# A change to a kernel

A Trainium2 kernel in Tile. Each change is traced through the code before it is run; then its result is given, and at the end why.

## The inputs

From the reference program:

~~~python
D_MODEL = 1024
BATCH = 1
SEQ = 1024
DEPTH = 2
GRID_W = 64
CTX_LEN = 256
N_EVEN = (DEPTH + 1) // 2
N_ODD = DEPTH // 2
D_FF = -(-8 * D_MODEL // (3 * 256)) * 256
RMS_EPS = 1e-6
FOURIER_CH = D_MODEL // 2
FOURIER_GROUPS = 4
FOURIER_GDIM = FOURIER_CH // FOURIER_GROUPS
HY_CH = D_MODEL - FOURIER_CH
HY_ORDER = 2
HY_SHORT = 3
HY_BANDS = 16
HY_EMB = 1 + 2 * HY_BANDS
HY_FILTER_HID = 64
HY_FAST_DECAY = 0.3
HY_SLOW_DECAY = 1.5
HY_DECAY_TARGET = 1e-2
AB_IN = FOURIER_CH + (HY_ORDER + 1) * HY_CH
NA_HEADS = 16
NA_HEAD_DIM = D_MODEL // NA_HEADS
NA_KH_MAX = 8
NA_KW = 16
NA_QCOLS = NA_KW
NA_KCOLS = 2 * NA_KW
kernel_name = "hybrid_fnet_hyena_natten_dit"
_drawn_inputs = setup_inputs
def setup_inputs(seed: int = 0) -> dict:
    key = jax.random.key(seed)
    ks = jax.random.split(key, 26)
    D = D_MODEL
    def nrm(k, shape, s):
        return jax.random.normal(k, shape, jnp.float32) * s
    return {
        "x": nrm(ks[0], (BATCH, SEQ, D), 1.0),
        "c": nrm(ks[1], (BATCH, D), 1.0),
        "ctx": nrm(ks[2], (BATCH, CTX_LEN, D), 1.0),
        "c_ctx": nrm(ks[3], (D,), 1.0),
        "ada_w": nrm(ks[4], (DEPTH, D, 6 * D), 0.5 * D ** -0.5),
        "ada_b": nrm(ks[5], (DEPTH, 6 * D), 0.02),
        "norm1_g": 1.0 + nrm(ks[6], (DEPTH, D), 0.02),
        "norm2_g": 1.0 + nrm(ks[7], (DEPTH, D), 0.02),
        "ffn_w_gate": nrm(ks[8], (DEPTH, D, D_FF), D ** -0.5),
        "ffn_w_up": nrm(ks[9], (DEPTH, D, D_FF), D ** -0.5),
        "ffn_w_down": nrm(ks[10], (DEPTH, D_FF, D), D_FF ** -0.5),
        "ab_w_in": nrm(ks[11], (N_EVEN, D, AB_IN), D ** -0.5),
        "ab_w_out": nrm(ks[12], (N_EVEN, FOURIER_CH + HY_CH, D), D ** -0.5),
        "hy_conv_w": nrm(ks[13], (N_EVEN, HY_SHORT, (HY_ORDER + 1) * HY_CH), HY_SHORT ** -0.5),
        "hy_conv_b": nrm(ks[14], (N_EVEN, (HY_ORDER + 1) * HY_CH), 0.02),
        "hy_f_w1": nrm(ks[15], (N_EVEN, HY_EMB, HY_FILTER_HID), HY_EMB ** -0.5),
        "hy_f_b1": nrm(ks[16], (N_EVEN, HY_FILTER_HID), 0.02),
        "hy_f_freq": 1.0 + nrm(ks[17], (N_EVEN, HY_FILTER_HID), 0.02),
        "hy_f_w2": nrm(ks[18], (N_EVEN, HY_FILTER_HID, HY_FILTER_HID), HY_FILTER_HID ** -0.5),
        "hy_f_b2": nrm(ks[19], (N_EVEN, HY_FILTER_HID), 0.02),
        "hy_f_w3": nrm(ks[20], (N_EVEN, HY_FILTER_HID, 2 * HY_ORDER * HY_CH), HY_FILTER_HID ** -0.5),
        "hy_bias": nrm(ks[21], (N_EVEN, HY_ORDER, HY_CH), 0.5),
        "na_w_qkv": nrm(ks[22], (N_ODD, D, 3 * D), D ** -0.5),
        "na_w_out": nrm(ks[23], (N_ODD, D, D), D ** -0.5),
        "na_rpb": nrm(ks[24], (N_ODD, NA_HEADS, 2 * NA_KH_MAX - 1, 2 * NA_KW - 1), 0.1),
        "final_g": 1.0 + nrm(ks[25], (D,), 0.02),
    }
def setup_inputs(seed=0):
    import zlib
    import numpy as np
    out = dict(_drawn_inputs(seed))
    spreads = {}
    factors = {'norm1_g': 8.0,
     'norm2_g': 6.653,
     'hy_conv_b': 8.0,
     'hy_f_w1': 3.333,
     'hy_f_b1': 8.0,
     'hy_f_freq': 8.0,
     'hy_f_w2': 2.947,
     'hy_f_b2': 8.0,
     'hy_f_w3': 3.165,
     'na_rpb': 8.0,
     'final_g': 2.813}
    for name, (base, spread) in spreads.items():
        noise = np.random.default_rng([zlib.crc32(name.encode()), seed]).standard_normal(out[name].shape)
        drawn = base * np.exp(spread * noise) if base else spread * noise
        out[name] = __import__('jax').numpy.asarray(drawn.astype(out[name].dtype))
    for name, factor in factors.items():
        out[name] = (out[name] * factor).astype(out[name].dtype)
    return out
~~~

## The kernel

This version passes the check below. Parts that the changes do not touch are left out, as marked.

~~~python
import math
from contextlib import ExitStack, nullcontext
import numpy as np
import concourse.bass as bass
import concourse.tile as tile
from concourse import mybir
from concourse.masks import make_identity
F32 = mybir.dt.float32
F32R = mybir.dt.float32r
F16 = mybir.dt.float16
AF = mybir.ActivationFunctionType
ALU = mybir.AluOpType
AX = mybir.AxisListType.X
MUL, ADD, SUB, MAX, MIN = ALU.mult, ALU.add, ALU.subtract, ALU.max, ALU.min
P = 128
D = 1024
KB = D // P
# ... lines 18 to 46 left out
def _blk(m):
    kk, n = m.shape
    return m.reshape(kk // P, P, n).transpose(1, 0, 2)
def hyena_consts(L):
    f = np.float32
    H = L // 2
    nb = H // P
# ... lines 54 to 69 left out
    wa = win[ia].reshape(nb, P, HC)
    wb = win[ib].reshape(nb, P, HC)
# ... lines 72 to 96 left out
    def fwd(mats, by_freq):
        out = np.zeros((4, nb, P, 2, nb, P), np.float16)
        for i, m in enumerate(mats):
            for j, part in enumerate(_parts16(m)):
                b = part.reshape(nb, P, nb, P)
                out[i, :, :, j] = b.transpose(2, 1, 0, 3) if by_freq else b
        return out.reshape(4, nb, P, 2 * nb * P)
# ... lines 104 to 116 left out
    for i, m in enumerate(ff):
        for j, part in enumerate(_parts16(m.reshape(nb, P, 2, H // 2))):
# ... lines 119 to 121 left out
    out["ff"] = fold.reshape(4, 2, P, 2 * H)
# ... lines 123 to 131 left out
    for e in (0, 1):
        for j, part in enumerate(_parts16(vf[2 * e][:Q])):
            vfe[:, :, e, j] = part.reshape(nq, P, nb, P).transpose(2, 1, 0, 3)
        for j, part in enumerate(_parts16(vi[2 * e][:, :Q])):
            vie[e, :, :, j] = part.reshape(nb, P, Q)
        i, swap = (1, True) if e == 0 else (3, False)
        for j, part in enumerate(_parts16(halves(vf[i], swap))):
            vfo[:, :, e, j] = part.reshape(nb, P, nb, P).transpose(2, 1, 0, 3)
        for j, part in enumerate(_parts16(halves(vi[i].T, swap).T)):
            vio[:, e, :, :, j] = part.reshape(nb, P, 2, Q).transpose(2, 0, 1, 3)
    vie = vie.reshape(2, 2, nq, P, 2, Q).transpose(1, 3, 0, 2, 4, 5)
    vio = vio[:, ::-1].transpose(0, 3, 1, 2, 4, 5)
    out.update(vfe=vfe.reshape(nb, P, 2 * H), vfo=vfo.reshape(nb, P, 4 * H),
               vke=vie.reshape(2, P, 4 * H), vko=vio.reshape(2, P, 8 * H))
    for k, v in (("vje", vie), ("vjo", vio)):
        out[k] = v.reshape(v.shape[:-1] + (2, P)).transpose(5, 0, 1, 2, 3, 4, 6).reshape(2, 2, P, -1)
# ... lines 148 to 150 left out
    nb = H // P
# ... lines 152 to 156 left out
def make_consts():
# ... lines 158 to 170 left out
    for i, m in enumerate((c, s)):
        for j, part in enumerate(_hilo(m)):
            fc[i, :, j] = part.reshape(4, P, 512)
# ... lines 174 to 216 left out
class Builder:
# ... lines 218 to 226 left out
        self.pko = ent(tc.tile_pool(name="pk", bufs=4))
        self.pw = ent(tc.tile_pool(name="pw", bufs=2))
        self.pp = ent(tc.tile_pool(name="pp", bufs=6, space=bass.MemoryType.PSUM))
        self.pq = ent(tc.tile_pool(name="pq", bufs=2, space=bass.MemoryType.PSUM))
# ... lines 231 to 234 left out
        self.held = False
# ... lines 236 to 254 left out
        self.tk = (getattr(self, "tk", 0) + 1) % 8
# ... lines 256 to 259 left out
        return self.pko.tile([P, w], dt, tag="tk", name=self.nm("tk"))
    def PS(self):
        self.pk = (self.pk + 1) % self.banks
        return self.PQ() if self.pk >= 6 else self.pp.tile([P, 512], F32, tag="ps", name=self.nm("ps"))
    def PP(self):
        return self.pp.tile([P, 512], F32, tag="ps", name=self.nm("ps"))
    def PQ(self):
        return self.pq.tile([P, 512], F32, tag="pq", name=self.nm("pq"))
    def W(self, tag, name, dt=F32, w=1024):
        return self.pw.tile([P, w], dt, tag=tag, name=self.nm(name), bufs=4 if tag == "ws" else 2)
    def C(self, w, dt=F32, p=P):
        return self.cp.tile([p, w], dt, name=self.nm("c"), tag=self.nm("ct"))
    def DR(self, shape):
        return self.dr.tile(shape, F32, name=self.nm("d"), tag=self.nm("dt"))
    def ld(self, out, in_):
        self.last_ld = self.nc.sync.dma_start(out, in_).ins
# ... lines 276 to 280 left out
        if self.taps is not None and name in self.taps:
# ... lines 282 to 284 left out
    def mm(self, o, l, r, st, sp):
        self.last_mm = self.nc.tensor.matmul(o, l, r, start=st, stop=sp).ins
# ... lines 287 to 291 left out
    def pair2(self, tags=("wh", "wl")):
        return [self.W(g, n, F32R) for g, n in zip(tags, ("wh", "wl"))]
    def shifted(self, tag, name, w=1024):
        return self.W(tag, name, F32R, SLOT)[:, SHIFT:SHIFT + w]
    def pair1(self):
        return self.shifted("wh", "wh"), self.shifted("wl", "wl")
    def pair3(self):
        self.p3 = (self.p3 + 1) % 4
        tags = ("ws", "ws") if self.p3 % 2 == 0 else ("wh", "wl")
        return [self.shifted(g, n) for g, n in zip(tags, ("wh", "wl"))]
    def weights(self, src, w=1024, cut=False, keep=None, wide=False, load=None, sums=None):
        st = self.S4() if wide else self.W("ws", "ws")
# ... lines 304 to 307 left out
        (load or self.ld)(st.rearrange("p (n k) -> p n k", n=cut) if cut else st[:, :w], src)
# ... lines 309 to 312 left out
    def mat(self, w, dt=F32R):
        self.mk ^= 1
        return self.W(("wh", "wl")[self.mk], "mat", dt, w)
    def cmat(self, w, src, view=None, small=False, shift=False):
# ... lines 317 to 321 left out
        st = self.W("ws", "cs", F16, w)
# ... lines 323 to 330 left out
    def cmat2(self, src, shift=False):
        st = self.W("ws", "cs", F16, 2048)
        self.ld(st, src)
        out = []
        for j in (0, 1):
# ... lines 336 to 341 left out
            out.append(m)
        return out
    def cast(self, w, src):
        self.mj = (self.mj + 1) % 4
        m = self.W(("wh", "ws", "wl", "ws")[self.mj], "mat", F32R, w)
# ... lines 347 to 357 left out
    def lin(self, wh, wl, off, ks, x, pcs, view=lambda x: x):
        acc = {pc: self.PS() for pc in pcs}
        n = len(ks)
        for i, kb in enumerate(ks):
            sl = slice(off + i * P, off + (i + 1) * P)
            for w, part in ((wh, 0), (wh, 1), (wl, 0)):
                for pc in pcs:
                    self.mm(acc[pc][:, :WID[pc]], w[:, sl], view(x.ap(part, kb, pc)),
                            i == 0 and w is wh and part == 0, i == n - 1 and w is wl)
        return acc
    def new_act(self, pcs=PCS, wide=True, blocks=range(KB)):
        act = Act()
        for pc in (0, 1):
            for b in blocks if pc in pcs else ():
                if wide:
                    t = self.S4(F32R)
                    act.put(0, b, pc, t[:, :512])
                    act.put(1, b, pc, t[:, 512:])
                else:
                    act.put(0, b, pc, self.S2(F32R))
                    act.put(1, b, pc, self.S2(F32R))
        if 2 in pcs:
            bl = list(blocks)
            for i in range(0, len(bl), 2):
                for part in (0, 1):
                    t = self.S2(F32R)
                    for j in range(2):
                        act.put(part, bl[i + j], 2, t[:, j * 256:(j + 1) * 256])
        return act
    def new_act16(self, pc, b):
        act = Act()
        w = WID[pc]
        t = self.S4(F16, 2048) if pc < 2 else self.S2(F16, 1024)
        for k in range(4):
            act.put(k % 2, b + k // 2, pc, t[:, k * w:k * w + w])
        return act
    def setup(self):
        nc, a = self.nc, self.a
        self.ident = self.C(P)
        make_identity(nc, self.ident)
        self.ones = self.C(P)
        nc.vector.memset(self.ones, 1.0)
        self.eps = self.C(1)
        nc.vector.memset(self.eps, EPS)
        self.mask = self.C(4)
        self.gs = self.C(40)
        self.ada = {(l, c): self.C(48) for l in (0, 1) for c in (0, 1)}
        self.adab = self.C(96)
    def setup_late(self):
        a = self.a
        self.ld(self.mask, a["mask"])
        self.ld(self.gs, a["gs"])
# ... lines 410 to 416 stand in the diff
        def columns(m, ps):
            col = self.PS()
            for j in (0, 1):
                row = self.G()
                nc.vector.tensor_copy(row[0:2, :], ps[j][0:2, :])
                for k in range(4):
                    nb = 4 * j + k
                    with self.follow(last):
                        self.mm(col[:, 2 * nb:2 * nb + 2], row[0:2, k * P:(k + 1) * P], self.ident[0:2, 0:2], True, True)
            sl = slice(m * 8, m * 8 + 8)
            for c in (0, 1):
                t = self.ada[(0, c)]
                nc.vector.tensor_tensor(t[:, sl], col[:, 0:16].rearrange("p (n c) -> p c n", c=2)[:, c],
                                        self.adab[:, sl], ADD)
                if m == 1:
                    nc.vector.scalar_tensor_tensor(t[:, sl], t[:, sl], 1.0, self.gs[:, 0:8], op0=ADD, op1=MUL)
        ps = {}
        for m in (1, 0):
            ps[m] = [self.PP(), self.PP()]
            for kb in range(KB):
                w = self.W("ws", "ws") if m == 0 and kb > KB - 3 else self.S4()
                self.ldr(w, a["ada_k"][m, kb])
                for j in (0, 1):
                    last = nc.tensor.matmul(ps[m][j][0:2, :], cond[:, 2 * kb:2 * kb + 2], w[:, j * 512:(j + 1) * 512],
                                            start=kb == 0, stop=kb == KB - 1).ins
                yield
        for m in (1, 0):
            columns(m, ps[m])
    def load_cond(self, conds=(0, 1), wide=True, act=True):
        self.cond = []
        for nme in [("c", "c_ctx")[i] for i in conds]:
            t = self.S4() if wide else None
            t = [t[:, :512], t[:, 512:]] if wide else [self.S2(), self.S2()]
            for j, x in enumerate(t):
                self.ld(x, self.a[nme][:, j * 512:(j + 1) * 512].partition_broadcast(P))
                if act:
                    self.nc.scalar.activation(x, x, AF.Silu)
            self.cond.append(t)
    def ada_group(self, l, m, conds, where):
        nc, a = self.nc, self.a
        def load(nb):
            if where == "ws":
                t = self.W("ws", "ws")
                self.ld(t, a["ada_w"][l, nb])
                return [t[:, :512], t[:, 512:]]
            t = self.mat(1024, F32) if where == "mat" else self.S4()
            (self.ld if where == "mat" else self.ldr)(t, a["ada_w"][l, nb])
            return [t[:, :512], t[:, 512:]]
        ahead = l == 0 and m < 5
        ready = [load(m * 8)] if ahead else []
        for nb in range(m * 8, m * 8 + 8):
            if not ahead or nb < m * 8 + 7:
                ready.append(load(nb + len(ready)))
            self.ada_block(l, nb, ready.pop(0), conds)
            yield
        self.ada_done(l, m, conds)
    def ada_block(self, l, nb, st, conds):
        for c in reversed(conds):
            half = self.pt.tile([P, 2], F32, tag="ah", name=self.nm("ah"))
            init = self.adab[:, l * 48 + nb:l * 48 + nb + 1]
            for j in (0, 1):
                o = st[j] if c == 0 else self.T()
                to = self.ada[(l, c)][:, nb:nb + 1] if j else half[:, 0:1]
                self.nc.vector.tensor_tensor_reduce(o, st[j], self.cond[c][j], 1.0, init, MUL, ADD, to)
                init = to
    def ada_done(self, l, m, conds):
        sl = slice(m * 8, m * 8 + 8)
        for c in conds:
            t = self.ada[(l, c)]
            if m in (1, 4):
                g = (0 if m == 1 else 2) + l
                self.nc.vector.scalar_tensor_tensor(t[:, sl], t[:, sl], 1.0, self.gs[:, g * 8:g * 8 + 8],
                                                    op0=ADD, op1=MUL)
    def ada_stream(self, groups, n):
        blocks = [(l, m, m * 8 + k, conds) for l, m, conds in groups for k in range(8)]
        def step(b, st):
            l, m, nb, conds = b
            self.ada_block(l, nb, [st[:, :512], st[:, 512:]], conds)
            if nb % 8 == 7:
                self.ada_done(l, m, conds)
        own = [self.S4() for _ in range(3)]
        for k in range(0, n, 3):
            with self.follow(self.last_hi):
                for t, b in zip(own, blocks[k:k + 3]):
                    self.lda(t, self.a["ada_w"][b[0], b[2]])
            yield
            with self.follow(self.last_lo):
                for t, b in zip(own, blocks[k:k + 3]):
                    step(b, t)
            yield
        for k, b in enumerate(blocks[n:]):
            t = own[k % 3]
            with self.follow(self.last_ldr):
# ... lines 510 to 515 stand in the diff
        for m in ms:
            yield from self.ada_group(0, m, (0, 1), where)
    def ada_col(self, l, pc, m, b):
        return self.ada[(l, 1 if pc == 2 else 0)][:, m * 8 + b:m * 8 + b + 1]
    def square(self, x, b, pc):
        nc = self.nc
        w = WID[pc]
        t = self.TK()
        nc.scalar.activation(t[:, :w], x, AF.Square)
        if pc not in self.sq:
            self.sq[pc] = [t[:, :w]]
        else:
            acc = self.sq[pc][0]
            nc.vector.tensor_tensor(acc, acc, t[:, :w], ADD)
    def rms_begin(self, pc, accs=None, c0=0):
        return self.rms_root(*self.rms_sum(pc, accs, c0))
    def rms_sum(self, pc, accs=None, c0=0):
        n = WID[pc] // P
        accs = accs or self.sq.pop(pc)
        ps = self.PS() if self.banks == 8 else self.PQ()
        for j in range(n):
            sl = slice(c0 + j * P, c0 + (j + 1) * P)
            for i, acc in enumerate(accs):
                self.mm(ps[:, 2 * j:2 * j + 1], acc[:, sl], self.ones[:, 0:1], i == 0, i == len(accs) - 1)
        return ps, n
    def rms_root(self, ps, n):
        nc = self.nc
        c = self.pt.tile([P, 16], F32, tag="st", name=self.nm("st"))
        nc.scalar.activation(c[:, :n], ps[:, :2 * n].rearrange("p (n k) -> p n k", k=2)[:, :, 0], AF.Sqrt,
                             scale=1.0 / D, bias=self.eps)
        self.last_rec = nc.vector.reciprocal(c[:, :n], c[:, :n]).ins
        return c
    def rms_end(self, pc, c, copy=True):
        nc = self.nc
        w = WID[pc]
        t = self.T()
        for j in range(w // P):
            self.last_mul = nc.scalar.mul(t[:, j * P:(j + 1) * P], self.ident, c[:, j:j + 1]).ins
        ps = self.PS() if self.banks == 8 else self.PQ()
        self.mm(ps[:, :w], self.ones, t[:, :w], True, True)
        if copy:
            nc.scalar.copy(t[:, :w], ps[:, :w])
            return t
        return ps
    def rms(self, pcs):
        cs = [self.rms_begin(pc) for pc in pcs]
        return [self.rms_end(pc, c) for pc, c in zip(pcs, cs)]
    def norm_block(self, x, b, pc, l, m, act, r):
# ... lines 564 to 575 left out
    def first_norm(self, u):
# ... lines 577 to 584 left out
        sq = self.C(10)
# ... lines 586 to 593 left out
        nc.scalar.activation(sq, sq, AF.Sqrt, scale=1.0 / D, bias=self.eps)
# ... lines 595 to 601 left out
        for pc in PCS:
# ... lines 603 to 605 left out
            for b in range(KB):
# ... lines 607 to 609 left out
                if pc < 2:
                    u.t.update(self.new_act(pcs=(pc,), blocks=(b,)).t)
# ... lines 612 to 622 left out
    def filter_mlp(self):
# ... lines 624 to 630 left out
        vec = self.C(3)
# ... lines 632 to 663 left out
        self.alt = self.C(6, F32R)
        self.ldr(self.alt, a["sgn"][:, 512:518])
        self.skip = self.C(8)
# ... lines 667 to 669 left out
    def filter_raw(self, sq, raws, os=(0, 1)):
        nc, a = self.nc, self.a
        nb = 4 if sq == "l" else 1
# ... lines 673 to 677 left out
        ws, todo = [], [(b, s) for b in range(nb) for s in (0, 1)]
        def load():
            if todo:
                ws.append(self.S2())
                self.ld(ws[-1], a["win_" + sq][todo.pop(0)])
# ... lines 683 to 690 left out
        load()
        yield
        for b in range(nb):
            for s, lh in ((0, self.ta[sq]), (1, self.tb[sq])):
                w = ws.pop(0)
                load()
# ... lines 697 to 713 left out
    def filter_sum(self, sq, o, raw):
        nc, a = self.nc, self.a
        nb = 4 if sq == "l" else 1
# ... lines 717 to 740 left out
        if sq == "l":
            tp = self.PP()
# ... lines 743 to 748 left out
        nrm, rn, kap = self.C(4), self.C(4), self.C(4)
# ... lines 750 to 821 left out
    def spectrum_l(self, o, raw, tot):
# ... lines 823 to 851 left out
        def operands():
            for i in classes:
# ... lines 854 to 859 left out
                for p in (0, 1):
                    mt = self.cast2(a["ff_l"][i, p])
                    for k in (0, 1):
                        if i % 2 == 0:
                            if p == 0:
                                even.append(sums(i, k))
# ... lines 866 to 879 left out
        ready = [next(ops), next(ops)]
        yield
        for i in classes:
            cls, eo = i % 2, i // 2
            kept = []
            for p in (0, 1):
# ... lines 886 to 888 left out
                for k in (0, 1):
                    xh, xl, mt = ready.pop(0)
# ... lines 891 to 896 left out
                    ready.append(next(ops, None))
# ... lines 898 to 907 left out
                for f in (0, 1):
# ... lines 909 to 912 left out
                    if cls == 0 or p == 0:
                        t = self.S2()
                        nc.scalar.copy(t, accs[f])
                        kept.append(t)
# ... lines 917 to 943 left out
    def in_proj(self, u, norm, fill, four, conv):
        nc, a = self.nc, self.a
        self.cw = self.C(48)
        self.ld(self.cw, a["conv"])
        self.cws = self.C(48)
# ... lines 949 to 957 left out
        def filled(i):
            todo = [g for g, n in fill for _ in range(n[min(i, len(n) - 1)])]
            if i > 7:
                todo.append(four)
            if i == 14:
                todo.append(conv)
# ... lines 964 to 983 left out
        for pc in PCS:
            accs = [self.PS(), self.PS()]
            for kb in range(KB):
                next(norm, None)
                for r, (wh, wl) in enumerate(pairs):
                    for w, part in ((wh, 0), (wh, 1), (wl, 0)):
                        self.mm(accs[r][:, :WID[pc]], w[:, kb * P:kb * P + P], u.ap(part, kb, pc),
                                kb == 0 and w is wh and part == 0, kb == KB - 1 and w is wl)
# ... lines 992 to 997 left out
        for i, nb in enumerate(order[2:], 2):
            wh, wl = self.weights(a["w_in"][nb])
            acc = {pc: self.PS() for pc in PCS}
            for kb in range(KB):
                for w, part in ((wh, 0), (wh, 1), (wl, 0)):
                    for pc in PCS:
                        self.mm(acc[pc][:, :WID[pc]], w[:, kb * P:kb * P + P], u.ap(part, kb, pc),
                                kb == 0 and w is wh and part == 0, kb == KB - 1 and w is wl)
                next(work, None)
                if i == 2 and kb == 3:
# ... lines 1008 to 1053 left out
    def forward_c(self, o):
# ... lines 1055 to 1057 left out
        PS = self.PS if o == 0 else self.PQ
        if o == 0:
            ms = [self.S2(F32R), self.S2(F32R)]
            for i in range(4):
                self.ldr(ms[i // 2][:, i % 2 * 256:i % 2 * 256 + 256], a["vf_c"][i, 0])
        for j in (0, 1):
# ... lines 1064 to 1068 left out
            tr.append((hi, lo))
        yield
        for cls in (0, 1):
            spec = []
            for i in (cls, 2 + cls):
                xh, xl = tr[(i + i // 2) % 2]
                mt = ms[i // 2][:, i % 2 * 256:i % 2 * 256 + 256] if o == 0 else self.cmat(256, a["vf_c"][i, 0])
# ... lines 1076 to 1079 left out
                spec.append(ps)
# ... lines 1081 to 1119 left out
    def parts(self, after=None):
# ... lines 1121 to 1129 left out
    def turned(self):
        nc = self.nc
        self.tr = []
        for j in range(8):
# ... lines 1134 to 1139 left out
            self.tr.append((hi, lo))
            yield
    def gate_rows(self, pc):
        self.xrow, self.xrev = [], []
        for cb in range(4):
# ... lines 1145 to 1150 left out
            self.xrow.append(x)
            self.xrev.append(r)
# ... lines 1153 to 1201 left out
    def inverse_first(self, ahead):
# ... lines 1203 to 1205 left out
        for j in (0, 1):
            c = []
            for r in (0, 1):
# ... lines 1209 to 1224 left out
                c.append((self.T(), self.T()))
# ... lines 1226 to 1240 left out
            def sums(x0, x1, y0, y1, op, t, ka, kb):
# ... lines 1242 to 1245 left out
                for src, k in ((t, ka), (x0, kb)):
# ... lines 1247 to 1253 left out
    def inverse_last(self, y, fl):
        nc, a = self.nc, self.a
        V = nc.vector
        C, x, late = [], [], []
# ... lines 1258 to 1265 left out
        for r in (0, 1):
            acc = [self.PS() for _ in range(4)]
            first = set()
            ms = self.cmat2(a["vke_l"][r], True)
            for e, m in enumerate(ms):
# ... lines 1271 to 1279 left out
            ms = [self.cmat2(a["vko_l"][r, :, c:c + 2048], True) for c in (0, 2048)]
            if r:
                for cb in range(4):
                    x.append(self.S4())
# ... lines 1284 to 1286 left out
            for cb in range(4):
                for e, i in ((0, 3), (1, 1)):
                    for h, m in enumerate(ms[e]):
# ... lines 1290 to 1297 left out
                if r == 0:
                    V.tensor_tensor(rv, A, B, SUB)
                    C.append(t)
                    continue
                V.tensor_tensor(rv, B, A, SUB)
                y.t.update(self.new_act(pcs=(0, 1), wide=False, blocks=(4 + cb,)).t)
                v = self.T()
                V.tensor_tensor(v, C[cb], t, ADD)
                V.tensor_tensor(C[cb], C[cb], t, SUB)
# ... lines 1307 to 1309 left out
        for cb in range(4):
            V.tensor_tensor(C[cb], C[cb], x[cb][:, 512:], MUL)
            self.split(C[cb], y.ap(0, 4 + cb, 1), y.ap(1, 4 + cb, 1))
    def inverse_c(self, o, y):
# ... lines 1314 to 1319 left out
        ms = {}
        for part, fi, i in mats:
            ms[i] = self.cmat(512, a["vi_c"][0, i, :, 0:1], lambda t: t.rearrange("p (f c) -> p f c", c=512), False, True)
        for cb in range(4):
            for part, fi, i in mats:
                yh, yl = (q[:, cb * P:(cb + 1) * P] for q in Y[(0, i, 0) if i < 2 else (1, i - 2, 0)])
                m = ms[i]
# ... lines 1327 to 1355 left out
    def folded(self, p0, p1, H, q, qn, po_eng):
# ... lines 1357 to 1370 left out
        for k, (src, w) in enumerate(((pe, H), (po, H), (pm, P))):
            hi, lo = [t[:, k * P:k * P + P] for t in both] if both else (self.S2(F32R, w), self.S2(F32R, w))
            self.split(src[:, :w], hi, lo)
            prs.append((hi, lo))
        return prs
    def channels(self, prs, cg, nb, PS):
        outs = []
        both = [self.S2(F32R), self.S2(F32R)] if nb == 1 else None
        for k, (src, off, nbk) in enumerate(((prs[0], 0, nb), (prs[1], 128, nb), (prs[2], 0, 1))):
# ... lines 1380 to 1393 left out
            outs.append((dh, dl))
        return outs
    def fourier_load(self, sq):
# ... lines 1397 to 1401 left out
        return cg, cgf, self.C(4), self.C(4), self.C(4)
# ... lines 1403 to 1442 left out
    def fourier_l(self, y):
# ... lines 1444 to 1462 left out
        for g in range(4):
            ae, ao, am = ops.pop(g)
            ye, yo = self.PP(), self.PP()
# ... lines 1466 to 1490 left out
            y.t.update(self.new_act(pcs=(0, 1), wide=g < 2, blocks=(g,)).t)
# ... lines 1492 to 1494 left out
    def fourier_c(self, y):
# ... lines 1496 to 1504 left out
        for k in range(7):
            if k >= 3:
# ... lines 1507 to 1509 left out
                ps = got.pop(k - 3)
                self.fourier_out(ps[:, 0:128], ps[:, 128:256], raw, P, self.T)
                raws.append(raw)
            if 0 <= k - 2 < 4:
                ae, ao, am = opd.pop(k - 2)
# ... lines 1515 to 1520 left out
            if 0 <= k - 1 < 4:
                opd[k - 1] = self.channels(prs.pop(k - 1), cg, 1, self.PS)
# ... lines 1523 to 1533 left out
    def out_proj(self, wname, y, groups, h, l, m, after, fill, ada):
# ... lines 1535 to 1538 left out
        ready = []
        def fetch():
            next(ada, None)
            if todo:
                g, k, nb = todo.pop(0)
                if k < 2:
                    ready.append(self.weights(a[wname][nb:nb + 2, :, k * 512:k * 512 + 512].rearrange("n p k -> p n k"),
                                              1024, 2))
                else:
                    ready.append(self.weights(a[wname][nb]))
# ... lines 1549 to 1554 left out
        for g, pcs in enumerate(groups):
            if g == 0:
                accs, begun = {}, set()
                for k, nb0 in ((0, 0), (0, 2), (1, 0), (1, 2)):
                    wh, wl = ready.pop(0)
# ... lines 1560 to 1582 left out
            for nb in range(0 if g else 4, KB):
                wh, wl = ready.pop(0)
# ... lines 1585 to 1591 left out
            for _ in ada:
# ... lines 1593 to 1626 left out
    def scale_x(self, l, m):
        nc = self.nc
        ad = self.ada[(l, 0)]
        t, r = self.C(2), self.C(2)
# ... lines 1631 to 1650 left out
    def scale_u_begin(self):
        nc = self.nc
        t = self.cw[:, 20:28]
        for c in (0, 1):
            for j in (0, 1):
                nc.vector.tensor_reduce(t[:, 2 * j + c:2 * j + c + 1], self.ada[(1, c)][:, j * 8:j * 8 + 8], axis=AX, op=MAX,
# ... lines 1657 to 1659 left out
    def scale_u(self, t):
# ... lines 1661 to 1666 left out
        for c in (0, 1):
            ad = self.ada[(1, c)][:, :16]
# ... lines 1669 to 1679 left out
    def weights16(self, src, s):
        st = self.W("ws", "ws")
# ... lines 1682 to 1686 left out
    def scale_w(self, key, groups):
# ... lines 1688 to 1691 left out
        for j, k in enumerate(groups):
            t = self.C(2)
# ... lines 1694 to 1706 left out
    def wino_second(self, h, l, m, r):
        nc = self.nc
        dsh = self.C(4)
        ad = self.ada[(l, 0)]
        nc.vector.tensor_tensor(dsh, ad[:, m * 8 + 4:m * 8 + 8], ad[:, m * 8:m * 8 + 4], SUB)
        def out(key, j, src):
            hi, lo = self.pair((key, j), l == 1 or len(self.X) < 17)
            nc.scalar.copy(hi, src)
            los.append(nc.vector.tensor_tensor(lo, src, self.raw_part(hi), SUB).ins)
# ... lines 1716 to 1724 left out
        for j in range(4):
            t11, t21 = self.raw.pop(j), self.raw.pop(j + 4)
# ... lines 1727 to 1730 left out
            ts.append([t11, t12, None, t21])
# ... lines 1732 to 1768 left out
    def bound(self, src, col):
        with self.follow(self.last_hi):
            self.nc.scalar.activation(self.junk, src, AF.Abs, accum_out=col)
    def hl(self):
        self.mk ^= 1
        return self.W(("wh", "wl")[self.mk], "hl", F16, 2048)
    def wino_weights(self, src, done=None, half=None, key=None):
        nc = self.nc
        st = []
        if half is not None:
            for x in src:
                for c in (0, 512):
                    st.append(half())
                    self.ld(st[-1], x[:, c:c + 512])
            a11, a12, a21, a22 = st
        else:
            for x in src:
                st.append(self.W("ws", "ws"))
# ... lines 1787 to 1794 left out
        elif done is None:
            wh = self.W("wh", "wh", F32R)
            wl = self.W("wl", "wl", F32R)
# ... lines 1798 to 1866 left out
    def ffn(self, l, u, h, hs, second, after, keep=None, begun={}):
# ... lines 1868 to 1893 left out
        else:
            wsums = self.C(4 * NFB)
# ... lines 1896 to 1920 left out
        if l == 0:
            sums2 = self.wsc["next"] = self.C(4 * NFB)
# ... lines 1923 to 1956 left out
        for i in range(NFB // 2):
# ... lines 1958 to 2016 left out
            for k, t in ks:
                sums(k, t)
                if l == 0:
# ... lines 2020 to 2022 left out
                    hidden.append((k, x))
            if i == 0 and u is not None:
                with self.follow(self.last_hi):
                    for t in self.cond:
# ... lines 2027 to 2035 left out
        ad = self.ada[(l, 0)][:, 40:48]
        nc.vector.tensor_scalar(ad, ad, inv[:, 0:1], inv[:, 1:2], op0=MUL, op1=MUL)
        if l == 0:
            nc.vector.tensor_scalar(ad, ad, self.wsc[(0, 1)][1], None, op0=MUL)
            ad = self.ada[(0, 1)][:, 40:48]
            nc.vector.tensor_scalar(ad, ad, inv[:, 0:1], inv[:, 2:3], op0=MUL, op1=MUL)
        self.down(l, bops, sops, hidc, hs, h, todo, after, keep, dsc)
    def down(self, l, bops, sops, hidc, hs, h, todo, after, keep, ds):
# ... lines 2044 to 2047 left out
        def operands(asrc, bsrc, own, last):
# ... lines 2049 to 2053 left out
            f = self.S4() if own < 2 else self.W("ws", "ws")
# ... lines 2055 to 2099 left out
        sets = [[self.PP() for _ in range(4)], [self.PP(), self.PP(), self.PQ(), self.PQ()]]
# ... lines 2101 to 2113 left out
        ready, mark = [], (None, None, None)
        for p, (ak, bk, r, pc, final) in enumerate(seq):
            acc = sets[p % 2]
            late = []
            for i in range(n2):
# ... lines 2119 to 2122 left out
                ops = ready.pop(0) if ready else fetch(p, i)
# ... lines 2124 to 2130 left out
                if p == 6 and i >= n2 - (4 if l else 3):
                    late.append((i, ops))
# ... lines 2133 to 2139 left out
            if p < 6:
                ready = [fetch(p + 1, i) for i in (0, 1)]
# ... lines 2142 to 2164 left out
        if l == 0:
            done = (x for g in (done, after(1)) for x in g)
            acc = [self.PP() for _ in range(4)]
            for kb in range(NFB):
                if kb in (1, 3, 5, 7, 9, 13, 17):
                    hook()
                if kb in (4, 8, 12, 16):
                    load_h((kb // 2 - 2, kb // 2 - 1), 2)
                t = self.S2(F16, 1024)
                f = t[:, 512:].bitcast(F32)
                with self.follow(self.last_ldr):
                    self.ldr(f, hidc[kb // 2][:, kb % 2])
                with self.follow(self.last_hi), self.follow(self.last_lo):
                    self.split_scaled(f, t, ds[:, 2:3])
                f = self.W("ws", "ws") if kb % 5 < 4 else self.S4()
                with self.follow(mark[0]), self.follow(mark[1]), self.follow(mark[2]):
                    self.ld(f.rearrange("p (r k) -> p r k", r=2), w[kb].rearrange("r p k -> p r k"))
                    wh, wl = self.split_scaled(f, self.hl(), ds[:, 0:1])
                for nb in range(KB):
                    o = acc[nb // 2][:, nb % 2 * 256:nb % 2 * 256 + 256]
                    with self.follow(end):
                        for k, (x, c) in enumerate(((wh, 0), (wh, 256), (wl, 0))):
                            m = nc.tensor.matmul(o, x[:, nb * P:(nb + 1) * P], t[:, c:c + 256],
                                                 start=kb == 0 and k == 0 and nb % 2 == 0,
                                                 stop=kb == NFB - 1 and k == 2, skip_group_check=True)
# ... lines 2190 to 2197 left out
    def values(self, u):
        nc, a = self.nc, self.a
        self.vd = self.DR([10 * P, D])
        mx = self.C(20)
        for tbs in ((0, 1, 2, 3), (4, 5, 6, 7, 8, 9)):
            for ch in range(2):
                acc = {tb: self.PS() for tb in tbs}
                for kp in range(4):
                    wh, wl = self.weights16(a["wv"][ch, kp], self.wsc["v"][0])
                    with self.follow(self.end if kp == 0 else None):
                        for tb in tbs:
                            pc, off = (2, (tb - 8) * P) if tb >= 8 else (tb // 4, (tb % 4) * P)
                            for j in (0, 1):
                                kb = 2 * kp + j
                                xh, xl = (u.ap(p, kb, pc)[:, off:off + P] for p in (0, 1))
                                h, lo = (w[:, j * 512:(j + 1) * 512] for w in (wh, wl))
                                self.mm(acc[tb], xh, h, kb == 0, False)
                                self.mm(acc[tb], xh, lo, False, False)
                                self.mm(acc[tb], xl, h, False, kb == KB - 1)
# ... lines 2217 to 2223 left out
        m1, m2 = self.C(1), self.C(1)
        self.vs, self.vsi = self.C(1), self.C(1)
# ... lines 2226 to 2237 left out
    def attn_prep(self, pr, u):
# ... lines 2239 to 2242 left out
        def lin(wh, wl, pc, acc, view=lambda x: x):
            acc[pc] = self.PQ()
            for kb in range(KB):
                for w, part in ((wh, 0), (wh, 1), (wl, 0)):
                    self.mm(acc[pc][:, :WID[pc]], w[:, kb * P:(kb + 1) * P], view(u.ap(part, kb, pc)),
                            kb == 0 and w is wh and part == 0, kb == KB - 1 and w is wl)
# ... lines 2249 to 2253 left out
        def value():
            c = len(filled)
            filled.append(c)
# ... lines 2257 to 2266 left out
            blocks = lambda x, w, b0, k: x[:, b0 * w:(b0 + k) * w].rearrange("p (b c) -> p b c", c=w)
            t = vt[c]
            nc.gpsimd.memset(blocks(t, 65, 0, n)[:, :, 64:65], 1.0)
            nc.scalar.activation(blocks(t, 65, 0, n)[:, :, :64], blocks(st, 64, 0, n), AF.Copy, scale=self.vs)
            for b0, k, lo in self.low_parts(vt, c):
                nc.vector.scalar_tensor_tensor(blocks(lo, 64, 0, k), blocks(st, 64, b0, k), self.vs,
                                               blocks(t, 65, b0, k)[:, :, :64], op0=MUL, op1=SUB)
# ... lines 2274 to 2319 left out
    def attention(self, u, fill):
        self.prep = {}
        self.held = True
# ... lines 2323 to 2328 left out
        load = (x for pr in range(8) for x in self.attn_load(pr))
        items, done = [], 0
        ahead = 1
        for k in range(64 + ahead):
            it = next(load, None)
            if it is not None:
                items.append(it)
# ... lines 2336 to 2351 left out
    def attn_item(self, head, hd, hf, c0, qs, kk, kc, vt, osb, out, cross):
# ... lines 2353 to 2356 left out
        if c0:
            t = self.W("ws", "bias", F32, 768)
# ... lines 2359 to 2370 left out
        for i in (0, 1):
# ... lines 2372 to 2377 left out
            loc.append(ps)
# ... lines 2379 to 2391 left out
        if cross:
            turns.pop(1)
# ... lines 2394 to 2410 left out
        for i in (0, 1):
            c = c0 + i
            ops = []
            for g in range(3):
                ops.append((pts[1 + i], g, c, 2 * (hf + g) + hd))
            for j in range(2):
                ops.append((pts[0], 2 * i + j, 4, 2 * j + hd))
# ... lines 2418 to 2443 left out
    def load_x(self, pc):
# ... lines 2445 to 2451 left out
                self.ld(t, a["ctx_t"][i])
                tiles += [t[:, :256], t[:, 256:]]
            return tiles
        tiles = []
        for b in range(KB):
            if pc == 0 and b % 2 == 0:
                w = self.S4()
            t = self.S2() if pc else w[:, b % 2 * 512:b % 2 * 512 + 512]
            self.ld(t, a["x_t"][b][:, pc * 512:pc * 512 + 512])
            tiles.append(t)
        return tiles
    def run(self):
        nc, a = self.nc, self.a
        self.setup()
        raws = {sq: ({}, {}) for sq in ("l", "c")}
        def weave(main, *others):
            for _ in main:
                for g, n in others:
                    for _ in range(n):
                        next(g, None)
        def drain(g):
            for _ in g:
                pass
        u = Act()
        ng = self.first_norm(u)
        mlp = self.filter_mlp()
        ada1 = self.ada_first()
        self.held = True
        next(ada1)
        next(mlp)
        self.setup_late()
        next(ng)
        next(mlp)
        drain(mlp)
        drain(ada1)
        next(ng)
        def filters():
            gens = [self.filter_raw("l", raws["l"], (o,)) for o in (0, 1)]
            next(gens[0])
            yield
            for o in (0, 1):
                tot = self.filter_sum("l", o, raws["l"][o])
                for k, _ in enumerate(gens[o]):
                    if k > 1 and k % 2 == 0:
                        next(tot)
                    yield
                for k, _ in enumerate(self.spectrum_l(o, raws["l"][o], tot)):
                    if o == 0 and k == 5:
# ... lines 2500 to 2506 stand in the diff
        y = Act()
        def four():
            y.t.update(self.new_act(pcs=(2,), blocks=range(4)).t)
            yield from self.fourier_c(y)
        def conv():
            yield from self.forward_c(0)
            yield from self.inverse_c(0, None)
            y.t.update(self.new_act(pcs=(2,), blocks=range(4, 8)).t)
            yield from self.forward_c(1)
            yield from self.inverse_c(1, y)
        fc, cc = four(), conv()
        self.in_proj(u, ng, ((long, (1, 2, 4, 5, 5, 5, 5, 5, 6, 0)), (filt, (0,) * 9 + (3, 3, 3, 3, 2)),
                             (ada, (0,) * 5 + (1, 1, 2, 1, 2, 1, 2, 1, 2, 1, 2))), fc, cc)
        self.held = False
        for i in range(8):
            self.tap(f"u{i}", u.ap(0, i, 0))
        drain(long)
        drain(ada)
        late = self.late_groups((4,), "s4")
        for g in (filt, fc):
            for _ in g:
                pass
        self.banks = 6
        self.xt, self.sums_due = {}, None
        for _ in self.turned():
            pass
        for k, (fb, cls) in enumerate(((0, 1), (0, 0), (1, 1), (1, 0), (2, 1), (3, 1), (2, 0), (3, 0))):
            for _ in self.unit(0, fb, cls):
                pass
            if k % 4 == 0:
                self.gate_rows(k // 4)
            self.turn_x(k)
            if k in (0, 1, 6):
                next(cc)
        self.parts()
        units = [self.unit(1, fb, cls, self.PQ if k % 4 == 3 else None, k in (2, 3))
                 for k, (fb, cls) in enumerate(((0, 1), (1, 1), (2, 1), (0, 0), (1, 0), (3, 1), (2, 0), (3, 0)))]
        for _ in range(2):
            next(cc)
        for _ in self.inverse_first(units[:4]):
            pass
        for k, g in enumerate(units):
            for _ in g:
                pass
            if k + 4 < 8:
                next(units[k + 4])
        self.parts()
        for i, _ in enumerate(self.inverse_last(y, self.fourier_l(y))):
# ... lines 2555 to 2573 left out
        def after1(pcs):
            spill(h, hs0, pcs)
            if 2 in pcs:
# ... lines 2577 to 2583 left out
                rest.append(rs[1])
            else:
                drain(first)
                rest.append(self.rms((1,))[0])
        def first_row():
            yield from self.wino_first(h, 0, 3, rest.pop())
# ... lines 2590 to 2629 left out
        ad = self.ada[(1, 0)]
        nc.vector.tensor_scalar(ad[:, 40:48], ad[:, 40:48], self.wsc[(1, 1)][1], None, op0=MUL)
        h2, o, h4 = Act(), Act(), Act()
        def load_o(b, pcs, load=None):
            for part in (0, 1):
# ... lines 2635 to 2638 left out
                for pc in pcs:
                    (load or self.ldr)(o.ap(part, b, pc).bitcast(F32), self.od[b][part][:, pc * 512:pc * 512 + 512])
# ... lines 2641 to 2650 left out
        def first_part(pc):
            for nb in range(KB):
                with self.follow(self.last_mul if pc and nb > 1 else None):
                    wh, wl = self.weights(a["w_out2"][nb, :, :768], 768, load=None if pc else self.ldr)
# ... lines 2655 to 2657 left out
                for kb in range(6):
                    if pc == 0 and nb == 0:
                        load_o(kb, (0,), self.ld)
                        yield 1
                    if pc == 0 and nb == 4 + kb // 3:
                        load_o(kb, (1,), self.ld)
                    if kb == 2:
# ... lines 2665 to 2668 left out
                    for w, part in ((wh, 0), (wh, 1), (wl, 0)):
                        self.mm(acc, w[:, kb * P:(kb + 1) * P], by_row(o.ap(part, kb, pc)),
                                kb == 0 and w is wh and part == 0, kb == 5 and w is wl)
# ... lines 2672 to 2704 left out
                (self.ldr if pc == 0 or b0 % 4 else self.ld)(
                    self.out[b0:b0 + n, :, OFF[pc]:OFF[pc] + w].rearrange("b p t -> p b t"),
                    t.rearrange("p (b t) -> p b t", b=n))
                if pc or b0 % 2:
                    yield
        def after4(pc):
            if pc == 0:
                c = self.rms_begin(0)
                yield
                yield from scale_out(0, self.rms_end(0, c))
                return
            c0 = (pc - 3) * 256
            sq = self.TK()
            nc.scalar.activation(sq[:, c0:c0 + 256], h4.ap(0, KB - 1, pc), AF.Square)
            c = self.rms_begin(pc, [self.sq[1][0], sq], c0)
            if pc == 3:
                yield from scale_out(pc, self.rms_end(pc, c, False))
                return
            r = self.rms_end(pc, c, False)
            yield
            y = r[:, :256].rearrange("p (b t) -> p b t", b=1).to_broadcast([P, 2, 256])
            ts = [t[:, j:j + 512] for t in (self.S4(), self.S4()) for j in (0, 512)]
            for b in range(KB):
                j = b % 2
                mul = nc.scalar.mul(ts[b // 2][:, j * 256:j * 256 + 256], h4.ap(0, b, pc), self.gs[:, 32 + b:33 + b]).ins
            for b in range(0, KB, 2):
                x = ts[b // 2].rearrange("p (b t) -> p b t", b=2)
                nc.vector.tensor_tensor(x, x, y, MUL)
                with self.follow(mul):
                    (self.ld if b % 4 else self.lda)(
                        self.out[b:b + 2, :, OFF[pc]:OFF[pc] + 256].rearrange("b p t -> p b t"), x)
        begun = {(0, 0): self.wino_begin(1, 0, 0, self.G)}
        c = self.rms_begin(1)
        begun[(0, 1)] = self.wino_begin(1, 0, 1, self.TK)
        r1 = self.rms_end(1, c)
        for m, x in enumerate(early):
            begun[(0, m)].w.update(x)
            begun[(0, m)].whole = True
        begun[(1, 0)] = self.wino_begin(1, 1, 0, self.G, self.TK)
        begun[(1, 1)] = self.wino_begin(1, 1, 1, self.TK, self.S2)
        begun[(2, 0)] = self.wino_begin(1, 2, 0, self.G, self.S2)
        self.ffn(1, None, h4, hs1, self.wino_second(h2, 1, 3, r1), after4, begun=begun)
def host_layout(i):
    f = {k: np.asarray(v) for k, v in i.items()}
    o = {}
    o["x_t"] = f["x"][0].T.reshape(KB, P, LAT)
    o["ctx_t"] = f["ctx"][0].T.reshape(4, 2, P, CTX).transpose(0, 2, 1, 3).reshape(4, P, 512)
    o["x_row"] = np.concatenate([f["x"][0], f["ctx"][0]]).reshape(10, P, D)
# ... lines 2753 to 2758 stand in the diff
    gs = np.concatenate([f["norm1_g"].reshape(16, P), f["norm2_g"].reshape(16, P), f["final_g"].reshape(8, P)])
    o["gs"] = gs.T
    def wblk(w):
        k, n = w.shape
        return w.reshape(k // P, P, n // P, P).transpose(2, 1, 0, 3).reshape(n // P, P, k)
    o["w_in"] = wblk(f["ab_w_in"][0])
    o["w_out"] = wblk(f["ab_w_out"][0])
    o["w_out2"] = wblk(f["na_w_out"][0])
    o["gate"] = np.stack([wblk(f["ffn_w_gate"][l]) for l in range(2)])
    o["up"] = np.stack([wblk(f["ffn_w_up"][l]) for l in range(2)])
    o["down"] = f["ffn_w_down"].reshape(2, NFB, P, 2, 512).transpose(0, 1, 3, 2, 4)
    qkv = f["na_w_qkv"][0]
    o["wq"] = wblk(qkv[:, :D])
    o["wk"] = wblk(qkv[:, D:2 * D])
    o["wv"] = qkv[:, 2 * D:].reshape(4, 2, P, 2, 512).transpose(3, 0, 2, 1, 4).reshape(2, 4, P, 1024)
    w1, w2 = f["hy_f_w1"][0], f["hy_f_w2"][0]
    z1 = np.zeros((66, P), np.float32)
    z1[:33, :64], z1[33:, 64:] = w1, w1
    z2 = np.zeros((P, P), np.float32)
    z2[:64, :64], z2[64:, 64:] = w2, w2
    o["w1f"], o["w2f"] = z1, z2
    o["mlpv"] = np.stack([np.tile(f[k][0], 2) for k in ("hy_f_b1", "hy_f_b2", "hy_f_freq")], axis=1)
    o["w3"] = np.concatenate([f["hy_f_w3"][0]] * 2, axis=0)
    cw = np.concatenate([f["hy_conv_w"][0], f["hy_conv_b"]], axis=0)
    o["conv"] = cw.reshape(4, 12, P).transpose(2, 0, 1).reshape(P, 48)
    o["skip"] = f["hy_bias"][0].reshape(8, P).T
    o["skiprow"] = f["hy_bias"][0].reshape(2, HC)
    rpb = f["na_rpb"][0]
    bias = np.full((16, 2, 4, P, 384), NEG, np.float32)
    for hf in range(2):
        for r in range(8):
            row = 8 * hf + r
            rs = min(max(row - 4, 0), 8)
            for c in range(4):
                for w in range(16):
                    qc = 16 * c + w
                    ws = min(max(qc - 8, 0), 48)
                    for kr in range(rs, rs + 8):
                        c0 = (kr - 4 * hf) * 32 + ws - KSTART[c]
                        dc = ws - qc + 15
                        bias[:, hf, c, r * 16 + w, c0:c0 + 16] = rpb[:, kr - row + 7, dc:dc + 16]
    o["bias"] = bias
    return {k: _f32(v) for k, v in o.items()}
def kernel(**inputs):
    import concourse.bacc as _bacc
    from concourse.bass_utils import run_bass_kernel_spmd as _run
    arrays = {**host_layout(inputs), **make_consts()}
    nc = _bacc.Bacc("TRN2", target_bir_lowering=False, num_devices=1, dynamic_dma_scratch_size=2048)
# ... lines 2807 to 2817 left out
    return np.ascontiguousarray(got.reshape(D, LAT).T).reshape(1, LAT, D)
~~~

## The check

Each version is built for the chip and then run in the instruction-level simulator with its race detector on. The run must end, and the outputs must be finite and agree with the reference within bounds. A version can fail by a data race, a semaphore race, a deadlock, NaN or inf, wrong values, a read of memory that it has not written, or a refusal by the build. The simulator fills memory that was never written with NaN and refuses most reads of bytes that still belong to an earlier tile. Tile gives a tile its slot at its first write; tiles of one tag take their slots in the order in which the code first writes them, while other ready work may be reordered; a deadlock over slots is found when the kernel is built.

## Change 1, to the kernel above

~~~diff
--- before.py
+++ after.py
@@ -410,7 +410,7 @@
         self.ld(self.adab, a["ada_b"])
     def ada_first(self):
         nc, a = self.nc, self.a
-        cond = self.C(16)
+        cond = self.condc = self.C(16)
         self.ld(cond, a["cond"])
         nc.scalar.activation(cond, cond, AF.Silu)
         yield
@@ -510,6 +510,25 @@
                 self.ldr(t, self.a["ada_w"][b[0], b[2]])
             with self.follow(self.last_lo):
                 step(b, t)
+            yield
+    def column_groups(self, ms):
+        nc, a = self.nc, self.a
+        blocks = [m * 8 + k for m in ms for k in range(8)]
+        ready = []
+        def load(nb):
+            t = self.W("ws", "ws")
+            self.ld(t, a["ada_c"][nb - 16])
+            ready.append(t)
+        load(blocks[0])
+        for k, nb in enumerate(blocks):
+            if k + 1 < len(blocks):
+                load(blocks[k + 1])
+            w = ready.pop(0)
+            col = self.PP()
+            for kb in range(KB):
+                self.mm(col[:, 0:2], w[:, kb * P:kb * P + P], self.condc[:, 2 * kb:2 * kb + 2], kb == 0, kb == KB - 1)
+            for c in (0, 1):
+                nc.vector.tensor_tensor(self.ada[(0, c)][:, nb:nb + 1], col[:, c:c + 1], self.adab[:, nb:nb + 1], ADD)
             yield
     def late_groups(self, ms, where):
         self.load_cond(wide=where == "s4")
@@ -2500,7 +2519,7 @@
                         next(gens[1])
                     yield
         long = filters()
-        ada = self.late_groups((2, 3), "ws")
+        ada = self.column_groups((2, 3))
         filt = (x for o in (0, 1) for g in (self.filter_raw("c", raws["c"], (o,)), self.spectrum_c(o, raws["c"][o]))
                 for x in g)
         self.Y = {}
@@ -2753,6 +2772,7 @@
     o["c"] = f["c"].reshape(1, D)
     o["c_ctx"] = f["c_ctx"].reshape(1, D)
     o["ada_k"] = f["ada_w"][0, :, :2 * D].reshape(KB, P, 2, D).transpose(2, 0, 1, 3)
+    o["ada_c"] = f["ada_w"][0, :, 2 * D:4 * D].reshape(KB, P, 16, P).transpose(2, 1, 0, 3).reshape(16, P, D)
     o["cond"] = np.stack([f["c"].reshape(KB, P), f["c_ctx"].reshape(KB, P)], axis=1).transpose(2, 0, 1).reshape(P, 16)
     o["ada_w"] = f["ada_w"].transpose(0, 2, 1).reshape(2, 48, P, D)
     o["ada_b"] = f["ada_b"].reshape(96, P).T
~~~

### Trace

1. Inventory by hunk.
   - Hunk 1 binds the 16-column tile from `self.C(16)` to `self.condc` as well.
   - Hunk 2 adds `column_groups`. It uses tag `ws` (4 slots, 1024 F32), tag `ps` (6 banks), `self.condc`, `self.adab`, `self.ada[(0, c)]` and DRAM `ada_c`.
   - Hunk 3 swaps `late_groups((2, 3), "ws")` for `column_groups((2, 3))`. This drops one `load_cond`, the `T()` outputs and the DVE reductions.
   - Hunk 4 adds `ada_c` of shape [16, 128, 1024].

2. Is `condc` written, and with the right values? `ada_first` executes `self.ld(cond, a["cond"])` and then the Silu in place before its first yield. `run` calls `next(ada1)` and `drain(ada1)` well before `in_proj`. `C` makes a unique tag for each call with `tag=self.nm("ct")`, so no later tile takes the slot. `cond` is stacked to [KB, 2, P] and transposed to [P, KB, 2], so column 2*kb+c holds conditioning c at feature kb*128+p. `self.condc[:, 2 * kb:2 * kb + 2]` takes both conditionings.

3. Host layout. The slice `[:, 2 * D:4 * D]` is [1024, 2048]. The reshape gives [kb, p, nb, n], and `transpose(2, 1, 0, 3)` gives [nb, p, kb, n], stored as [16, 128, 1024]. So `w[:, kb*P:kb*P+P]` is the [k = p, m = n] block for input rows kb*128+p and output column 2048+nb*128+n. The element counts agree: 1024*2048 = 16*128*1024.

4. Indices. `blocks` is 16..23 then 24..31.
   - First trip: `load(16)` reads `ada_c[0]`, then `load(17)` reads `ada_c[1]`, and `ready.pop(0)` is block 16.
   - Middle trip k=7, nb=23: `load(24)` reads `ada_c[8]`, which is output column 3072, the start of m=3.
   - Last trip k=15, nb=31: nothing is loaded and block 31 is popped. The largest index is 15.

   Old block nb in `ada_w` covers output columns nb*128 onward, and `adab[:, nb]` is the layer-0 bias of that block. All agree.

5. Arithmetic. `out = lhsT.T @ rhs` has K=128, M=128, N=2, so `col[n, c]` is the sum over the 8 kb. `kb == 0` starts the group and `kb == KB - 1` stops it. Each `col` is its own [P, 512] F32 tile, one whole bank, so no other accumulation group shares its zero region. The Trainium skill's PSUM page says a start clears bits over the whole bank, and here that is harmless. Columns 0 and 1 are written on all 128 partitions and only those are read, so no NaN is taken.

6. Operand legality. `w` and `condc` are both F32 in SBUF and the output is PSUM. The two adds each read one PSUM column and one SBUF column and write SBUF, so the limit of one PSUM input on VectorE is kept. The SBUF operands start at partition 0.

7. Is any post-processing lost? `ada_done` multiplies by `gs` only for `m in (1, 4)`. Groups 2 and 3 get only the bias, which the new add supplies. The old reduction used `adab` as its init, giving the same sum in another fp32 order.

8. Who else needed the dropped `load_cond`? `self.cond` is read by `ada_block` and by the layer-0 `ffn` loop. `late_groups((4,), "s4")` calls `load_cond` itself on its first step, before its own `ada_block`. No printed reader lies between `in_proj` and that generator. A first use in the omitted lines after `inverse_last` cannot be excluded, but group 4 has to run before layer 0's second norm.

9. Is `adab` ready? `setup_late` loads it before the filters, and `columns` already reads it. The columns 16..31 of `self.ada[(0, c)]` that are written here have no earlier writer in layer 0. Their consumers, the gate in `out_proj` and the shift in the norm, follow `drain(ada)`.

10. Yield counts. The old generator gave 8 yields per group, 16 in all, and the new one gives 16. The schedule `(0,) * 5 + (1, 1, 2, 1, 2, ...)` thus stays aligned, and the rest is drained after `in_proj`.

11. `ws` slots. Old: one tile ahead and one in use. New: the same, except at the group boundary, where block 24 is now loaded one step early, so one tile is held where none was. At every other step but the last the old generator already held one across the yield, so this load is no higher than the usual one. The peak inside a step is 2 of 4, as before. The release now comes from PE reads in place of DVE reads.

12. `ps` slots. Does `self.PP()` close a cycle? `col` is written, read and finished before the yield, adding one live bank. In `in_proj` from i=2, three `acc` tiles live through the trip. `spectrum_l` shows `accs[f]` for f in 0, 1, perhaps held across yields: 3+2+1 = 6 within `ps`, even if none of the five fell in `pq`. At i=8 `if i > 7` adds the first step of `fourier_c`, which puts nothing in `got` yet, and `long` still takes its 6 steps there. That would be 7 tiles over 8 banks. `PS` sends two of every eight calls to `PQ`, so whether six are in `ps` at that moment depends on omitted lines. `ada` steps and `four` steps do not nest, but a tile held by `got` would span an `ada` step. From i=9 `filt` runs `filter_raw` and then `spectrum_c`, whose bank use is left out.

13. Would a full `ps` be fatal? Only if every holder's last reader needs an instruction after `col`. The `acc` tiles do hold so, for their matmuls continue in later kb. The suspicion stays open and is limited to an unseen count; the printed lines reach 6.

14. Rotations. Dropped `T()` and `S2()` calls may shift rotating choices in omitted lines 236 to 259. They also free four [P, 512] tiles for the whole of `in_proj`, which relaxes space. `PP` does not touch `self.pk`, so the PS/PQ alternation is unchanged. `mk` is untouched too, as the old "ws" path did not call `mat`.

15. Ordering. Loads, matmuls and adds all go through tiles, so semaphores are generated for each. The PE writes `col` while VectorE reads only after the stop; the next `col` in that bank waits for the release. `ada_c` is only read from DRAM. How `a` is built from `arrays` is left out; `host_layout` passes every key through `_f32`.

16. Weighing. Layout, bias, indices and legality close on printed lines. The riskiest new access is the extra `ps` bank taken in the middle of `in_proj`. Its life within one step bounds it, with a slot deadlock found at build as the remaining possibility; a wrong value comes far behind. The forecast is a pass.

Verdict before the run: it passes the check (chance of passing: 80 in 100).

### Result

The version passed the check. It also gave the right result on a Trainium2 chip.

## Why change 1 passed

A near version deadlocked:

~~~text
DeadlockException: Deadlock detected!
Tile tk_1106_4414 (needed by I-4415, InstDMACopy from kernel.py::275) is waiting for a slot of tag 'tk' of pool 'pk' (bufs=4); all of that tag's slots are held by tk_1003_4015, tk_1015_4056, tk_1037_4176, tk_981_3872.
Tile pq_911_3542 (needed by I-3543, InstMatmult from kernel.py::286) is waiting for a slot of tag 'pq' of pool 'pq' (bufs=2); all of that tag's slots are held by pq_880_3391, pq_881_3392.
Tile ws_992_3978 (needed by I-3981, InstDMACopy from kernel.py::275) is waiting for a slot of tag 'ws' of pool 'pw' (bufs=4); all of that tag's slots are held by ws_907_3514, ws_950_3721, ws_982_3892, ws_984_3914.
[cut]
~~~

From that version to this one:

~~~diff
--- before.py
+++ after.py
@@ -525,5 +525,5 @@
                 load(blocks[k + 1])
             w = ready.pop(0)
-            col = self.PS()
+            col = self.PP()
             for kb in range(KB):
                 self.mm(col[:, 0:2], w[:, kb * P:kb * P + P], self.condc[:, 2 * kb:2 * kb + 2], kb == 0, kb == KB - 1)
~~~

The weak place is the PSUM slot that `column_groups` takes for each block in the middle of `in_proj`. The line that keeps it right is `col = self.PP()`. It always takes tag `ps` with 6 banks, and it leaves `self.pk` alone.

The near version differs only in `col = self.PS()`. That call steps `self.pk = (self.pk + 1) % self.banks`, and returns `self.PQ()` when the count is 6 or 7. So the 16 extra calls do two things. Some of the `col` tiles land in the two-slot `pq`, and later `PS` callers have their place in the rotation moved, except after the eighth and the sixteenth extra call, where the shift is a whole turn of eight; among those moved can be the `acc` tiles of `in_proj`, which stay open over all `kb` while other generators run between their matmuls.

The message fits: `pq_911_3542`, needed by the matmul `I-3543`, waits while `pq_880_3391` and `pq_881_3392` hold both slots. The waits on tags `tk` and `ws` are printed beside it; that they follow from the blocked matmul is likely, since the list is cut. Which code owns the two holders is not named; tiles kept open across yields are likely. With `PP` the passing kernel's PS/PQ pattern is unchanged, and `col` is finished before its yield.

The trace in hindsight. The forecast was right. Steps 12 and 14 decided it: step 14 has "`PP` does not touch `self.pk`, so the PS/PQ alternation is unchanged", which is the exact difference from the near version, though the trace did not rank it as the guard. Step 12 rested on left-out lines, and its count of 6 was partly a guess; the result settles that `ps` does not deadlock.

Step 14 is false in "They also free four [P, 512] tiles for the whole of `in_proj`": `late_groups((2, 3), "ws")` runs `load_cond(wide=where == "s4")`, so four `S2` tiles, but only from the generator's first step. The schedule gives `ada` five zeros first, so they were not held for all of `in_proj`. The doubt in step 8 over readers of `self.cond` is settled for this check.

To carry over. When a generator woven into others gains a PSUM tile, check whether its allocator also advances a shared rotation counter, since that moves later tiles between pools as well as taking one slot.
